# A change to a kernel

A Trainium2 kernel in Tile for eight cores. Each change is traced through the code before it is run; then its result is given, and at the end why.

## The inputs

From the reference program:

~~~python
D_MODEL = 2048
BATCH = 1
SEQ = 256
DEPTH = 1
CTX_LEN = 256
GRID_W = 64
Q_BLOCK = 128
ROPE_THETA = 10000.0
NORM_EPS = 1e-6
MLA_HEADS = 8
MLA_Q_LORA = 768
MLA_KV_LORA = 512
MLA_NOPE = 128
MLA_ROPE = 64
MLA_V = 128
GQA_HEADS = 8
GQA_KV_HEADS = 2
GQA_HEAD_DIM = 128
D_FF = 5632
CONV_W = 3
N_BRANCH = 2
KV_COLS = MLA_KV_LORA + MLA_ROPE + 2 * GQA_KV_HEADS * GQA_HEAD_DIM
Q_COLS = MLA_Q_LORA + GQA_HEADS * GQA_HEAD_DIM
GATE_COLS = N_BRANCH * D_MODEL
IN_COLS = KV_COLS + Q_COLS + GATE_COLS
KV_SPLITS = [MLA_KV_LORA, MLA_KV_LORA + MLA_ROPE, MLA_KV_LORA + MLA_ROPE + GQA_KV_HEADS * GQA_HEAD_DIM]
kernel_name = "hybrid_mla_gqa_convffn_dit_prefix"
_drawn_inputs = setup_float32
def setup_float32(seed: int = 0) -> dict:
    key = jax.random.key(0)
    ks = jax.random.split(key, 24)
    f32 = jnp.float32
    def nrm(k, shape, scale):
        return jax.random.normal(k, shape, f32) * scale
    def gain(k, shape):
        return 1.0 + 0.01 * jax.random.normal(k, shape, f32)
    L, D = DEPTH, D_MODEL
    return {
        "x": nrm(ks[0], (BATCH, SEQ, D), 1.0),
        "c": nrm(ks[1], (BATCH, D), 1.0),
        "ctx": nrm(ks[2], (BATCH, CTX_LEN, D), 1.0),
        "c_ctx": nrm(ks[3], (D,), 0.5),
        "w_ada": nrm(ks[4], (L, D, 6 * D), 0.5 * D ** -0.5),
        "b_ada": nrm(ks[5], (L, 6 * D), 0.01),
        "norm1_g": gain(ks[6], (L, D)),
        "w_in": nrm(ks[7], (L, D, IN_COLS), D ** -0.5),
        "mla_q_norm_g": gain(ks[8], (L, MLA_Q_LORA)),
        "w_q_up": nrm(ks[9], (L, MLA_Q_LORA, MLA_HEADS * (MLA_NOPE + MLA_ROPE)), MLA_Q_LORA ** -0.5),
        "mla_kv_norm_g": gain(ks[10], (L, MLA_KV_LORA)),
        "w_kv_up": nrm(ks[11], (L, MLA_KV_LORA, MLA_HEADS * (MLA_NOPE + MLA_V)), MLA_KV_LORA ** -0.5),
        "gqa_q_norm_g": gain(ks[12], (L, GQA_HEAD_DIM)),
        "gqa_k_norm_g": gain(ks[13], (L, GQA_HEAD_DIM)),
        "w_br_a": nrm(ks[14], (L, MLA_HEADS * MLA_V, D), (MLA_HEADS * MLA_V) ** -0.5),
        "w_br_b": nrm(ks[15], (L, GQA_HEADS * GQA_HEAD_DIM, D), (GQA_HEADS * GQA_HEAD_DIM) ** -0.5),
        "w_out": nrm(ks[16], (L, D, D), D ** -0.5),
        "norm2_g": gain(ks[17], (L, D)),
        "w_up": nrm(ks[18], (L, D, 2 * D_FF), D ** -0.5),
        "conv_w": nrm(ks[19], (L, CONV_W, 2 * D_FF), CONV_W ** -0.5),
        "conv_b": nrm(ks[20], (L, 2 * D_FF), 0.01),
        "w_down": nrm(ks[21], (L, D_FF, D), D_FF ** -0.5),
        "final_norm_g": gain(ks[22], (D,)),
    }
def setup_float32(seed=0):
    import zlib
    import numpy as np
    out = dict(_drawn_inputs(seed))
    spreads = {}
    factors = {'ctx': 4.397,
     'c_ctx': 3.467,
     'b_ada': 6.384,
     'norm1_g': 8.0,
     'mla_q_norm_g': 8.0,
     'w_q_up': 4.285,
     'mla_kv_norm_g': 8.0,
     'gqa_q_norm_g': 8.0,
     'gqa_k_norm_g': 8.0,
     'norm2_g': 8.0,
     'conv_b': 8.0,
     'final_norm_g': 5.664}
    for name, (base, spread) in spreads.items():
        noise = np.random.default_rng([zlib.crc32(name.encode()), seed]).standard_normal(out[name].shape)
        drawn = base * np.exp(spread * noise) if base else spread * noise
        out[name] = __import__('jax').numpy.asarray(drawn.astype(out[name].dtype))
    for name, factor in factors.items():
        out[name] = (out[name] * factor).astype(out[name].dtype)
    return out
def setup_inputs():
    return {k: jnp.asarray(v).astype(jnp.bfloat16) for k, v in setup_float32(0).items()}
~~~

## The kernel

This version passes the check below.

~~~python
import numpy as np
import ml_dtypes
import concourse.bass as bass
import concourse.tile as tile
from concourse import mybir
F32 = mybir.dt.float32
BF = mybir.dt.bfloat16
H = mybir.dt.float16
I32 = mybir.dt.int32
ACT = mybir.ActivationFunctionType
ALU = mybir.AluOpType
AX = mybir.AxisListType
P = 128
EPS = 1e-6
RG = [list(range(8))]
def input_shard_spec():
    m = ("core_a", "core_b", "hbm")
    return {
        "ctx": (None, m, None),
        "c": (None, m),
        "c_ctx": (m,),
        "w_ada": (None, m, None),
        "w_q_up": (None, None, m),
        "w_kv_up": (None, None, m),
        "w_br_a": (None, None, m),
        "w_br_b": (None, None, m),
        "w_out": (None, None, m),
        "w_down": (None, m, None),
        "final_norm_g": (m,),
    }
def _tables():
    t = np.arange(256)
    row, col = (t // 64).astype(np.float32), (t % 64).astype(np.float32)
    def cs(rot):
        half = rot // 2
        inv = np.float32(10000.0) ** (-np.arange(0, half, 2, dtype=np.float32) / np.float32(half))
        q = rot // 4
        C = np.zeros((rot, 256), np.float32)
        S = np.zeros((rot, 256), np.float32)
        R = np.zeros((rot, rot), np.float32)
        for a in range(2):
            ang = (row if a == 0 else col)[None, :] * inv[:, None]
            for pr in range(2):
                sl = slice(a * 2 * q + pr * q, a * 2 * q + pr * q + q)
                C[sl] = np.cos(ang)
                S[sl] = np.sin(ang)
            for i in range(q):
                R[a * 2 * q + i, a * 2 * q + q + i] = -1.0
                R[a * 2 * q + q + i, a * 2 * q + i] = 1.0
        return C, S, R
    Ca, Sa, Ra = cs(64)
    Cb, Sb, Rb = cs(128)
    I = np.eye(128, dtype=np.float32)
    one = np.ones((128, 128), np.float32)
    dup = np.zeros((128, 128), np.float32)
    dup[:64, :64] = np.eye(64)
    dup[:64, 64:] = np.eye(64)
    rotk = np.zeros((128, 128), np.float32)
    rotk[:64, :64] = Ra.T
    rotk[:64, 64:] = Ra.T
    blk = np.kron(np.eye(32, dtype=np.float32), np.ones((4, 4), np.float32))
    c1 = np.concatenate([I, one, blk], 1)
    c2 = np.concatenate([Rb.T, Cb, Sb, dup, rotk, np.concatenate([Ca, Sa], 0), np.concatenate([Ca, Ca], 0),
                         np.concatenate([Sa, Sa], 0)], 1)
    return c1.astype(np.float16), c2.astype(np.float16)
def kernel(tc, ins, outs):
    nc = tc.nc
    out = outs[0]
    c1np, c2np = _tables()
    c1d = nc.inline_tensor(c1np, name="const_a")
    c2d = nc.inline_tensor(c2np, name="const_b")
    sy, ve, sc, pe, gp = nc.sync, nc.vector, nc.scalar, nc.tensor, nc.gpsimd
    r_sc = sc.partition_id()
    r_pe = pe.partition_id()
    r_ve = ve.partition_id()
    r_gp = gp.partition_id()
    from contextlib import ExitStack
    with ExitStack() as es:
        es.enter_context(tc.manual_schedule(engines={mybir.EngineType.SP, mybir.EngineType.PE, mybir.EngineType.Activation}))
        sb = es.enter_context(tc.tile_pool(name="sb", bufs=1))
        ps = es.enter_context(tc.tile_pool(name="ps", bufs=1, space=bass.MemoryType.PSUM))
        wk = es.enter_context(tc.tile_pool(name="wk", bufs=2))
        def T(shape, dt, name, tag=None):
            return sb.tile(shape, dt, name=name, tag=tag or name)
        def mm_bank(name="mmb"):
            return ps.tile([P, 512], F32, name=name, tag="mm", bufs=6)
        def tr_bank(dt, n, name="trb"):
            return ps.tile([P, n], dt, name=name, tag="tr", bufs=2)
        G1 = T([P, 8224], H, "G1")
        G2 = T([P, 6240], H, "G2")
        G3 = T([P, 4160], H, "G3")
        g_ada1 = T([P, 8, 64], F32, "g_ada1")
        g_ada2 = T([P, 512], F32, "g_ada2")
        def blk(G, lo, n):
            return G[:, lo:lo + 8 * n].rearrange("p (r f) -> p r f", r=8)
        g_xn = [blk(G1, 4096 * i, 512) for i in range(2)]
        g_y = [blk(G1, 2048 * i, 256) for i in range(2)]
        g_f = [blk(G1, 4096 + 2064 * i, 258) for i in range(2)]
        g_u = blk(G2, 0, 520)
        g_c = blk(G2, 4160, 260)
        g_m = [blk(G2, 2048 * i, 256) for i in range(2)]
        g_o = [blk(G3, 2048 * i, 256) for i in range(2)]
        g_x1 = [blk(G3, 2080 * i, 260) for i in range(2)]
        g_a2, g_a5, g_ag = blk(g_ada2, 0, 16), blk(g_ada2, 128, 32), blk(g_ada2, 384, 16)
        def dep(ins_, after):
            for a in after:
                tc.add_manual_dep(ins_.ins, a.ins.name, mybir.DependencyInfo(mybir.DependencyClass.Sync, mybir.DependencyReason.DATA),
                                  reason="queue order")
        held = {"ctl": []}
        def load(dst, src, after=(), eng=None):
            i = (eng or sy).dma_start(out=dst, in_=src)
            dep(i, list(after))
            return i
        c1 = T([P, 384], H, "c1")
        xr = T([P, 2, 512], BF, "xr")
        load(xr[:, 0, :], ins["x"][0, bass.ds(r_sc * 32, 32), :].rearrange("t (q f) -> (t q) f", q=4), eng=sc)
        sc.preload_act_table_set("natural_log_exp_and_others")
        load(c1[:], c1d[:])
        load(xr[:, 1, :], ins["ctx"][0].rearrange("t (q f) -> (t q) f", q=4))
        cc_ = T([P, 2, 2], BF, "cc")
        load(cc_[:, 0, :], ins["c"][0].rearrange("(p j) -> p j", j=2))
        load(cc_[:, 1, :], ins["c_ctx"][:].rearrange("(p j) -> p j", j=2))
        wada_d = ins["w_ada"][0].rearrange("(p j) c -> p j c", j=2)
        adaw = []
        for ch in range(6):
            adaw.append(T([P, 2, 2048], BF, "adaw%d" % ch, tag=["A1", "A0", "A2", "A3", "big5", "wu0"][ch]) if ch < 2 else None)
        def load_ada(ch, after=()):
            if ch >= 2:
                adaw[ch] = T([P, 2, 2048], BF, "adaw%d" % ch, tag=["A1", "A0", "A2", "A3", "big5", "wu0"][ch])
            return load(adaw[ch][:], wada_d[:, :, ch * 2048:(ch + 1) * 2048], after)
        load_ada(1)
        load_ada(0)
        ident, ones = c1[:, 0:128], c1[:, 128:256]
        idb = T([P, P], BF, "idb")
        id32 = T([P, P], F32, "id32")
        blk32 = T([P, P], F32, "blk32")
        ve.tensor_copy(blk32[:], c1[:, 256:384])
        ve.tensor_copy(idb[:], ident)
        ve.tensor_copy(id32[:], ident)
        v1 = T([112, P], BF, "v1")
        load(v1[0:96, :], ins["b_ada"][0].rearrange("(b p) -> b p", p=P))
        load(v1[96:112, :], ins["norm1_g"][0].rearrange("(b p) -> b p", p=P))
        v2 = T([17, P], BF, "v2")
        ve.memset(v2[:], 1.0)
        r0 = 0
        voff = {}
        for n, k in (("mla_kv_norm_g", 4), ("gqa_k_norm_g", 1), ("gqa_k_norm_g", 1), (None, 2),
                     ("mla_q_norm_g", 6), (None, 2), ("gqa_q_norm_g", 1)):
            if n is not None:
                load(v2[r0:r0 + k, :], ins[n][0].rearrange("(b p) -> b p", p=P))
                voff.setdefault(n, (0, r0))
            r0 += k
        assert r0 == 17
        r_sp = sy.partition_id()
        win = ins["w_in"][0].rearrange("(j p) c -> p j c", p=P)
        wu = [T([P, 16, 256], BF, "wu0"), T([P, 16, 128], BF, "wu2"), T([P, 16, 128], BF, "wu3")]
        uc = bass.ds((r_sp // 2) * 256 + (r_sp // 4) * 64, 256)
        load(wu[0][:, 0:8], win[:, 0:8, uc])
        es.enter_context(nc.allow_low_precision(reason="fp16 activations"))
        cm = tc.collective(replica_groups=RG, sems=18, shared_outs=[G1[:], G2[:], G3[:], g_ada1[:], g_ada2[:]])
        cc = es.enter_context(cm)
        sems = list(cc.sems)
        def gather(dst, src, i, a2a=False):
            kw = dict(rearrange="R p S f -> S p R f") if a2a else dict(repeat="R p f -> S p R f")
            if src.dtype == H:
                src, d32 = src.bitcast(F32), dst.bitcast(F32)
            else:
                d32 = dst
            inc = cc.remote_dma_broadcast_einops(d32, src, remote_sem=sems[i], **kw)
            cc.wait_inc(sems[i], inc, acquire=[dst])
        epst = T([P, 3], F32, "epst")
        for i, f in enumerate((1.0, 128.0, 192.0)):
            ve.memset(epst[:, i:i + 1], EPS * f)
        def rsqrt(dst, src, scale, kind=0):
            f = (1.0, 128.0, 192.0)[kind]
            sc.activation(dst, src, ACT.Ln, bias=epst[:, kind:kind + 1], scale=scale * f)
            sc.activation(dst, dst, ACT.Exp, scale=-0.5)
        def warm(n, rhs=None):
            pw = ps.tile([P, 512], F32, name="pw", tag="tr", bufs=2)
            for _ in range(n):
                pe.matmul(pw[:, 0:256], ident, c1[:, 0:256] if rhs is None else rhs, start=True, stop=True)
        ss = T([P, 2], F32, "ss")
        dg = T([P, 2, 128], H, "dg")
        xnt = T([P, 1024], H, "xnt", tag="rbc")
        rs = T([P, 2], F32, "rs")
        px = []
        ce = T([P, 4], F32, "ce")
        ccf = cc_[:].rearrange("p v j -> p (v j)")
        sc.activation(ce[:], ccf, ACT.Exp, scale=-1.0)
        for v in (0, 1):
            sq = wk.tile([P, 512], H, name="sqx", tag="pp")
            sc.activation(sq[:], xr[:, v, :], ACT.Square, accum_out=ss[:, v:v + 1])
        pss_ = tr_bank(F32, 512, "pss_")
        pe.matmul(pss_[:, 0:2], blk32[:], ss[:], start=True, stop=True)
        rsqrt(rs[:], pss_[:, 0:2], 1.0 / 2048)
        for v in range(2):
            ve.tensor_scalar_mul(dg[:, v, :], ident, rs[:, v:v + 1])
        for v in range(2):
            pxv = mm_bank("pxv")
            for b in range(4):
                pe.matmul(pxv[:, b * 128:(b + 1) * 128], xr[:, v, b * 128:(b + 1) * 128], dg[:, v, :], start=True, stop=True)
            px.append(pxv)
        for h in range(2):
            for v in range(2):
                o = xnt[:, h * 512:(h + 1) * 512].rearrange("p (q b v t) -> p v q b t", q=2, b=4, v=2)[:, v]
                i = px[v][:].rearrange("p (b t q) -> p q b t", b=4, q=4)[:, 2 * h:2 * h + 2]
                for q in range(2):
                    if v == 0:
                        ve.tensor_copy(o[:, q], i[:, q])
                    else:
                        sc.activation(o[:, q], i[:, q], ACT.Copy)
            if h == 0:
                gather(g_xn[0], xnt[:, 0:512], 0)
        ve.tensor_scalar_add(ce[:], ce[:], 1.0)
        ve.reciprocal(ce[:], ce[:])
        sct = T([P, 2, 4], BF, "sct")
        cf = T([P, 2, 2], F32, "cf")
        ve.tensor_tensor(cf[:], cc_[:], ce[:].rearrange("p (v j) -> p v j", v=2), ALU.mult)
        ve.tensor_copy(sct[:, :, 0:2].rearrange("p j v -> p v j"), cf[:])
        ve.tensor_tensor(sct[:, :, 2:4].rearrange("p j v -> p v j"), cf[:], sct[:, :, 0:2].rearrange("p j v -> p v j"), ALU.subtract)
        pa = mm_bank("pa")
        for ch in (1, 0):
            for b in range(16):
                o = pa[:, (ch * 16 + b) * 4:(ch * 16 + b) * 4 + 4]
                for jj in range(2):
                    pe.matmul(o, adaw[ch][:, jj, b * 128:(b + 1) * 128], sct[:, jj, :], start=jj == 0, stop=jj == 1)
        ada1 = T([P, 64], F32, "ada1")
        pav = pa[:, 0:128].rearrange("p (b e v) -> p b e v", e=2, v=2)
        ve.tensor_copy(ada1[:].rearrange("p (b v) -> p b v", v=2), pav[:, :, 0])
        ve.tensor_tensor(ada1[:].rearrange("p (b v) -> p b v", v=2), ada1[:].rearrange("p (b v) -> p b v", v=2), pav[:, :, 1], ALU.add)
        gather(g_ada1[:], ada1[:], 2)
        gather(g_xn[1], xnt[:, 512:1024], 1)
        v1t = T([P, 112], F32, "v1t")
        pv = tr_bank(BF, 1024, "pv")
        pe.transpose(pv[:, 0:112], v1[:], idb[0:112, 0:112])
        ve.tensor_copy(v1t[:], pv[:, 0:112])
        v2t = T([P, 17], F32, "v2t")
        pv = tr_bank(BF, 1024, "pv2")
        pe.transpose(pv[:, 0:17], v2[:], idb[0:17, 0:17])
        ve.tensor_copy(v2t[:], pv[:, 0:17])
        vt = [v2t, None]
        def vcol(n, i=0, k=1):
            w, o = voff[n]
            return vt[w][:, o + i:o + i + k]
        s1 = T([P, 64], F32, "s1")
        got1 = ve.tensor_reduce(s1[:], g_ada1[:].rearrange("p r c -> p c r"), AX.X, ALU.add)
        load(wu[0][:, 8:16], win[:, 8:16, uc], after=[got1])
        load(wu[1][:], win[:, :, bass.ds((1 - r_sp // 6) * (r_sp * 128 + 576) + 512, 128)], after=[got1])
        c2 = T([P, 640], H, "c2")
        load(c2[:], c2d[:, 0:640])
        rotg, gC, gS = c2[:, 0:128], c2[:, 128:384], c2[:, 384:640]
        load(wu[2][:], win[:, :, bass.ds(r_sp * 128 + 1856, 128)])
        warm(22)
        vl = T([63, P], BF, "vl")
        ve.memset(vl[:], 0.0)
        a0 = r_sp * 704
        for k in range(4):
            voff["cv%d" % k] = (1, 11 * k)
        for r0, c0, n, w in ((0, 0, 5, 128), (6, 5632, 5, 128), (5, 640, 1, 64), (5, 5632 + 640, 1, 64)):
            p0 = 64 if c0 == 5632 + 640 else 0
            load(vl[33 + r0:33 + r0 + n, p0:p0 + w], ins["conv_b"][0][bass.ds(a0 + c0, n * w)].rearrange("(b p) -> b p", p=w))
            for k in range(3):
                load(vl[11 * k + r0:11 * k + r0 + n, p0:p0 + w], ins["conv_w"][0, k][bass.ds(a0 + c0, n * w)].rearrange("(b p) -> b p", p=w))
        load(vl[45:61, :], ins["norm2_g"][0].rearrange("(b p) -> b p", p=P))
        load(vl[61:63, :], ins["final_norm_g"][:].rearrange("(b p) -> b p", p=P))
        voff["norm2_g"], voff["fg"] = (1, 45), (1, 61)
        am = T([P, 2, 32], F32, "am")
        s1v = s1[:].rearrange("p (b v) -> p v b", v=2)
        for v in range(2):
            ve.tensor_tensor(am[:, v, 16:32], s1v[:, v, 0:16], v1t[:, 0:16], ALU.add)
            ve.tensor_tensor(am[:, v, 0:16], s1v[:, v, 16:32], v1t[:, 16:32], ALU.add)
            ve.scalar_tensor_tensor(am[:, v, 0:16], am[:, v, 0:16], 1.0, v1t[:, 96:112], ALU.add, ALU.mult)
        z = T([P, 16, 512], H, "z")
        for j in range(16):
            gx = g_xn[j // 8].rearrange("p r (j v t) -> p j v r t", j=8, v=2)[:, j % 8]
            for v in (0, 1):
                o = z[:, j, 0:256] if v == 1 else z[:, j, 256:512]
                o = o.rearrange("p (r t) -> p r t", r=8)
                if v == 1 and j in (4, 7, 10, 13):
                    gp.tensor_scalar(o, gx[:, v], am[:, v, j:j + 1], am[:, v, 16 + j:17 + j], ALU.mult, ALU.add)
                elif v == 0 or j in (2, 14):
                    ve.tensor_scalar(o, gx[:, v], am[:, v, j:j + 1], am[:, v, 16 + j:17 + j], ALU.mult, ALU.add)
                else:
                    sc.activation(o, gx[:, v], ACT.Identity, bias=am[:, v, 16 + j:17 + j], scale=am[:, v, j:j + 1])
        half = pe.snap((r_pe % 2) * 256)
        lat6 = pe.snap(256 - (r_pe // 6) * (1 - r_pe // 7) * 256)
        def stats(pstile, dstbuf):
            sq = wk.tile([P, 256], H, name="sq", tag="sq")
            sc.activation(sq[:], pstile[:, 0:256], ACT.Square)
            pt = tr_bank(F32, 512, "pst")
            for t in range(2):
                pe.matmul(pt[:, t:t + 1], sq[:, t * 128:(t + 1) * 128], ones[:, 0:1], start=True, stop=True)
            return ve.tensor_copy(dstbuf, pt[:, 0:2])
        ug = T([P, 3], F32, "ug")
        ve.tensor_copy(ug[:, 0:2], v2t[:, bass.ds(ve.snap((r_ve // 2) * 2 + voff["mla_kv_norm_g"][1]), 2)])
        ve.tensor_copy(ug[:, 2:3], v2t[:, bass.ds(ve.snap(r_ve + voff["mla_q_norm_g"][1]), 1)])
        su = T([P, 520], H, "su01")
        pus = [mm_bank("pu") for _ in range(2)]
        for j in range(16):
            for i in range(2):
                pe.matmul(pus[i][:, 0:256], wu[0][:, j, i * 128:(i + 1) * 128], z[:, j, bass.ds(half, 256)], start=j == 0, stop=j == 15)
        pc = mm_bank("pc")
        for j in range(16):
            if j == 6:
                for i in range(2):
                    done_u = ve.tensor_scalar_mul(su[:, i * 256:(i + 1) * 256], pus[i][:, 0:256], ug[:, i:i + 1])
                    stats(pus[i], su[:, 512 + 4 * i:516 + 4 * i].bitcast(F32))
                gather(g_u, su[:], 3)
            pe.matmul(pc[:, 0:256], wu[1][:, j, :], z[:, j, bass.ds(lat6, 256)], start=j == 0, stop=j == 15)
        pq = mm_bank("pq")
        for j in range(16):
            pe.matmul(pq[:, 0:256], wu[2][:, j, :], z[:, j, 256:512], start=j == 0, stop=j == 15)
        suc = T([P, 260], H, "suc")
        done_c = ve.tensor_scalar_mul(suc[:, 0:256], pc[:, 0:256], ug[:, 2:3])
        stats(pc, suc[:, 256:260].bitcast(F32))
        gather(g_c, suc[:], 4)
        wkv = T([P, 4, 256], BF, "wkv")
        load(wkv[:], ins["w_kv_up"][0].rearrange("(j p) c -> p j c", p=P), after=[done_c])
        wq = T([P, 6, 192], BF, "wq")
        prev = [load(wq[:], ins["w_q_up"][0].rearrange("(j p) c -> p j c", p=P))]
        c3 = T([P, 1024], H, "c3")
        load(c3[:], c2d[:, 640:1664])
        dupk, rotk = c3[0:64, 0:128], c3[0:64, 128:256]
        tq, kC, kS = [c3[:, 256 + 256 * i:512 + 256 * i] for i in range(3)]
        wg = [None, None]
        for b in (1, 0):
            wg[b] = T([P, 16, 256], BF, "wg%d" % b)
            prev.append(load(wg[b][:], win[:, :, bass.ds(r_sp * 256 + 2880 + 2048 * b, 256)], after=prev[-1:] if b else prev[-2:-1]))
        wbr = [None, None]
        for b, n in ((1, "w_br_b"), (0, "w_br_a")):
            wbr[b] = T([P, 8, 256], BF, "wbr%d" % b)
            prev.append(load(wbr[b][:], ins[n][0].rearrange("(j p) c -> p j c", p=P), after=prev[-2:-1]))
        wo = T([P, 16, 256], BF, "wo", tag="wu0")
        load_wo = (load(wo[:], ins["w_out"][0].rearrange("(j p) c -> p j c", p=P), ))
        prev.append(load_wo)
        xd = T([P, 2, 256], BF, "xd")
        load(xd[:], ins["x"][0].rearrange("(t p) d -> p t d", p=P)[:, :, bass.ds(r_sp * 256, 256)])
        prev.append(load_ada(2, after=prev[-2:-1]))
        prev.append(load_ada(3, after=prev[-2:-1]))
        load4 = load_ada(4)
        prev.append(load4)
        vlt = T([P, 63], F32, "vlt")
        vt[1] = vlt
        qbs = T([P, 2], F32, "qbs")
        stats(pq, qbs[:])
        qg = T([P, 256], H, "qg")
        ve.tensor_scalar_mul(qg[:], pq[:, 0:256], vcol("gqa_q_norm_g"))
        rsqrt(qbs[:], qbs[:], 1.0 / 128, 1)
        pr = mm_bank("pr")
        pe.matmul(pr[:, 0:256], rotg, qg[:], start=True, stop=True)
        qbr = T([P, 256], H, "qbr")
        tmp = wk.tile([P, 256], F32, name="ropet", tag="f32t", bufs=4)
        ve.tensor_tensor(tmp[:], pr[:, 0:256], gS, ALU.mult)
        ve.tensor_tensor(qbr[:], qg[:], gC, ALU.mult)
        ve.tensor_tensor(qbr[:], qbr[:], tmp[:], ALU.add)
        warm(10)
        def bcast_rows(col, n, name):
            pb = mm_bank(name)
            for t in range(n):
                pe.matmul(pb[:, t * 128:(t + 1) * 128], col[:, t:t + 1].to_broadcast([P, P]), id32[:], start=True, stop=True)
            return pb
        def bcast_sums(col, name):
            hl = T([P, 2, 4], BF, "hl" + name)
            ve.tensor_copy(hl[:, 0], col[:])
            ve.tensor_tensor(hl[:, 1], col[:], hl[:, 0], ALU.subtract)
            def mm():
                pb = mm_bank(name)
                for t in range(4):
                    for e in range(2):
                        pe.matmul(pb[:, t * 128:(t + 1) * 128], hl[:, e, t:t + 1].to_broadcast([P, P]), idb[:], start=e == 0, stop=e == 1)
                return pb
            return mm
        so = T([P, 2, 256], H, "so")
        kvh = ve.snap((r_ve // 4) * 256)
        kvs = ve.snap((r_ve // 4) * 4 + 512)
        kvg = gp.snap((r_gp // 4) * 256)
        kvp = pe.snap((r_pe // 4) * 256)
        gst = g_u[:, :, 512:520].bitcast(F32)
        es2 = ExitStack()
        es2.enter_context(tc.manual_schedule(engines={mybir.EngineType.DVE}))
        rk = T([P, 4], F32, "rk")
        ve.tensor_copy(rk[:].rearrange("p (h t) -> p h t", h=2), g_u[:, 4:6, bass.ds(kvs, 4)].bitcast(F32))
        bg = bcast_sums(rk, "pbg")
        rkv = T([P, 4], F32, "rkv")
        t8 = T([P, 2, 4], F32, "t8")
        ve.tensor_tensor(t8[:], gst[:, 0:2], gst[:, 2:4], ALU.add)
        ve.tensor_tensor(rkv[:].rearrange("p (h t) -> p h t", h=2), t8[:, :, 0:2], t8[:, :, 2:4], ALU.add)
        vraw = T([P, 2, 256], H, "vraw")
        gp.tensor_copy(vraw[:], g_u[:, 6:8, bass.ds(kvg, 256)])
        prg = mm_bank("prg")
        pe.matmul(prg[:, 0:256], rotg, g_u[:, 5, bass.ds(kvp, 256)], start=True, stop=True)
        bk = bcast_sums(rkv, "pbk")
        pbg = bg()
        pbk = bk()
        rkb = T([P, 512], F32, "rkb")
        rsqrt(rkb[:], pbg[:], 1.0 / 128)
        rkvb = T([P, 512], F32, "rkvb", tag="rbc")
        rsqrt(rkvb[:], pbk[:], 1.0 / 512)
        kg = T([P, 256], H, "kg")
        t1 = wk.tile([P, 256], F32, name="ropet", tag="f32t", bufs=4)
        t2 = wk.tile([P, 256], F32, name="ropeu", tag="f32u")
        ve.tensor_tensor(t2[:], g_u[:, 5, bass.ds(kvh, 256)], gC, ALU.mult)
        ve.tensor_tensor(t1[:], prg[:, 0:256], gS, ALU.mult)
        ve.tensor_tensor(kg[:], t1[:], t2[:], ALU.add)
        def ckv(i, h=None):
            s = g_u[:, 2 * (i // 2):2 * (i // 2) + 2, (i % 2) * 256:(i % 2) * 256 + 256]
            return s if h is None else s[:, h]
        sb_ = []
        for qt in range(2):
            pss = mm_bank("pssb")
            q_ = qbr[:, qt * 128:(qt + 1) * 128]
            pe.matmul(pss[:, 0:256], q_, g_u[:, 4, bass.ds(kvp, 256)], start=True, stop=True)
            pe.matmul(pss[:, 256:512], q_, kg[:], start=True, stop=True)
            sb_.append(pss)
        pk = mm_bank("pk")
        for i in range(4):
            pe.matmul(pk[:].rearrange("p (h t) -> p h t", h=2), wkv[:, i, 0:128], ckv(i), start=i == 0, stop=i == 3)
        def row_max(pss, rscale, qt, nm, cols=None):
            mx = wk.tile([P, 1], F32, name="mx", tag="mx" + nm)
            if cols is None:
                ve.tensor_reduce(mx[:], pss[:], AX.X, ALU.max)
            else:
                ve.tensor_tensor_reduce(pss[:], pss[:], cols, 1.0, -3.0e38, ALU.mult, ALU.max, mx[:])
            ve.scalar_tensor_tensor(mx[:], mx[:], -1.0, rscale[:, qt:qt + 1], ALU.mult, ALU.mult)
            return mx
        def expo(pss, rscale, qt, nm, mx):
            pp = wk.tile([P, 512], H, name="pp", tag="pp" if nm == "a" else "ppb")
            sm = wk.tile([P, 1], F32, name="sm", tag="sm" + nm)
            sc.activation(pp[:], pss[:], ACT.Exp, bias=mx[:], scale=rscale[:, qt:qt + 1], accum_out=sm[:])
            return pp, sm
        def inv(sm, nm):
            ve.reciprocal(sm[:], sm[:])
            di = wk.tile([P, 128], H, name="di", tag="di" + nm)
            ve.tensor_scalar_mul(di[:], ident, sm[:])
            return di
        def turn(pT, pp, di, qt, on_act):
            pt = mm_bank("ppt")
            for kt in range(4):
                pe.matmul(pt[:, kt * 128:(kt + 1) * 128], pp[:, kt * 128:(kt + 1) * 128], di[:], start=True, stop=True)
            o, i = pT[:, :, qt * 128:(qt + 1) * 128], pt[:].rearrange("p (k q) -> p k q", k=4)
            if on_act:
                sc.activation(o, i, ACT.Copy)
            else:
                ve.tensor_copy(o, i)
        def av(vtl, pT, osl):
            po = mm_bank("po")
            for kt in range(4):
                pe.matmul(po[:, 0:256], vtl[:, kt, :], pT[:, kt, :], start=kt == 0, stop=kt == 3)
            return ve.tensor_copy(osl, po[:, 0:256])
        mxb = [row_max(sb_[qt], qbs, qt, "b", rkb[:]) for qt in range(2)]
        eb = [expo(sb_[qt], qbs, qt, "b", mxb[qt]) for qt in range(2)]
        kn = T([P, 512], H, "kn")
        ve.tensor_tensor(kn[:], pk[:], rkvb[:], ALU.mult)
        dib = [inv(eb[qt][1], "b") for qt in range(2)]
        pvt = tr_bank(H, 1024, "pvt")
        for t in range(4):
            pe.transpose(pvt[:, t * 128:(t + 1) * 128], vraw[:, t // 2, (t % 2) * 128:(t % 2) * 128 + 128], ident)
        vb = T([P, 4, 128], H, "vb")
        sc.activation(vb[:], pvt[:, 0:512].rearrange("p (k q) -> p k q", k=4), ACT.Copy)
        rq = T([P, 2], F32, "rq")
        ve.tensor_reduce(rq[:], g_c[:, 0:6, 256:260].bitcast(F32).rearrange("p i t -> p t i"), AX.X, ALU.add)
        rsqrt(rq[:], rq[:], 1.0 / 768, 2)
        pd = mm_bank("pd")
        pe.matmul(pd[:].rearrange("p (h t) -> p h t", h=2), dupk, g_c[0:64, 6:8, 0:256], start=True, stop=True)
        prk = mm_bank("prk")
        pe.matmul(prk[:, 0:256], rotk, g_c[0:64, 7, 0:256], start=True, stop=True)
        wqr = T([P, 6, 128], BF, "wqr")
        gp.tensor_copy(wqr[:, :, 0:64], wq[:, :, 128:192])
        for a in range(2):
            gp.tensor_scalar_mul(wqr[:, :, 64 + a * 32:80 + a * 32], wq[:, :, 128 + a * 32 + 16:128 + a * 32 + 32], -1.0)
            gp.tensor_copy(wqr[:, :, 80 + a * 32:96 + a * 32], wq[:, :, 128 + a * 32:128 + a * 32 + 16])
        pqn = mm_bank("pqn")
        for i in range(6):
            pe.matmul(pqn[:, 0:256], wq[:, i, 0:128], g_c[:, i, 0:256], start=i == 0, stop=i == 5)
        pqr = mm_bank("pqr")
        for i in range(6):
            pe.matmul(pqr[:, 0:256], wqr[:, i, :], g_c[:, i, 0:256], start=i == 0, stop=i == 5)
        t1 = wk.tile([P, 256], F32, name="ropet", tag="f32t", bufs=4)
        t2 = wk.tile([P, 256], F32, name="ropeu", tag="f32u")
        kp = T([P, 512], H, "kp")
        ve.tensor_tensor(t2[:], pd[:, 256:512], kC, ALU.mult)
        ve.tensor_tensor(t1[:], prk[:, 0:256], kS, ALU.mult)
        ve.tensor_tensor(kp[:, 256:512], t1[:], t2[:], ALU.add)
        sc.activation(kp[:, 0:256], pd[:, 0:256], ACT.Copy)
        qn = T([P, 256], H, "qn")
        sc.activation(qn[:], pqn[:, 0:256], ACT.Copy)
        qp = T([P, 256], H, "qp")
        ve.tensor_tensor(qp[:], pqr[:, 0:256], tq, ALU.mult)
        pTb = T([P, 4, 256], H, "pTb")
        for qt in range(2):
            turn(pTb, eb[qt][0], dib[qt], qt, True)
        rsqrt(rkv[:], rkv[:], 1.0 / 512)
        sa_ = []
        for qt in range(2):
            pss = mm_bank("pssa")
            for n, (qq, kk) in enumerate(((qn, kn), (qp, kp))):
                pe.matmul(pss[:], qq[:, qt * 128:(qt + 1) * 128], kk[:], start=n == 0, stop=n == 1)
            sa_.append(pss)
        av(vb, pTb, so[:, 1, :])
        gather(g_o[1], so[:, 1, :], 5)
        pvv = mm_bank("pvv")
        for t in range(4):
            for i in range(4):
                pe.matmul(pvv[:, t * 128:(t + 1) * 128], ckv(i, t // 2)[:, (t % 2) * 128:(t % 2) * 128 + 128], wkv[:, i, 128:256], start=i == 0, stop=i == 3)
        mxa = [row_max(sa_[qt], rq, qt, "a") for qt in range(2)]
        ea = [expo(sa_[qt], rq, qt, "a", mxa[qt]) for qt in range(2)]
        dia = [inv(ea[qt][1], "a") for qt in range(2)]
        va = T([P, 4, 128], H, "va")
        ve.tensor_tensor(va[:], pvv[:].rearrange("p (t d) -> p t d", t=4), rkv[:].unsqueeze(2).to_broadcast([P, 4, 128]), ALU.mult)
        gates = T([P, 2, 2, 256], H, "gates")
        pgs = {}
        def gate_mm(b, m):
            pg = mm_bank("pg")
            for j in range(16):
                pe.matmul(pg[:, 0:256], wg[b][:, j, m * 128:(m + 1) * 128], z[:, j, 256:512], start=j == 0, stop=j == 15)
            pgs[b, m] = pg
        def gate_act(b, m):
            return sc.activation(gates[:, b, m, :], pgs[b, m][:, 0:256], ACT.Tanh, scale=0.5)
        pTa = T([P, 4, 256], H, "pTa")
        turn(pTa, ea[0][0], dia[0], 0, True)
        turn(pTa, ea[1][0], dia[1], 1, True)
        av(va, pTa, so[:, 0, :])
        gather(g_o[0], so[:, 0, :], 6)
        es2.close()
        gate_mm(1, 0)
        sc.preload_act_table_set("exp_and_others")
        hold_o = gate_act(1, 0)
        dep(load_wo, [hold_o])
        gate_mm(1, 1)
        gate_act(1, 1)
        sm_ = T([P, 2, 256], H, "smrg")
        tbs = []
        def br(b, m):
            pb = mm_bank("pbr")
            for h in range(8):
                pe.matmul(pb[:, 0:256], wbr[b][:, h, m * 128:(m + 1) * 128], g_o[b][:, h, :], start=h == 0, stop=h == 7)
            return pb
        for m in range(2):
            pb = br(1, m)
            tb = wk.tile([P, 256], F32, name="tb", tag="f32u")
            ve.scalar_tensor_tensor(tb[:], gates[:, 1, m, :], 1.0, pb[:, 0:256], ALU.add, ALU.mult)
            tbs.append(tb)
        for m in range(2):
            gate_mm(0, m)
            gate_act(0, m)
        sc.preload_act_table_set("natural_log_exp_and_others")
        done_m = []
        for m in range(2):
            pb = br(0, m)
            ta = wk.tile([P, 256], F32, name="ta", tag="f32t", bufs=4)
            ve.scalar_tensor_tensor(ta[:], gates[:, 0, m, :], 1.0, pb[:, 0:256], ALU.add, ALU.mult)
            done_m.append(ve.tensor_tensor(sm_[:, m, :], ta[:], tbs[m][:], ALU.add))
            gather(g_m[m], sm_[:, m, :], 9 + m)
        dep(load4, done_m[1:])
        late = T([P, 4096], F32, "late", tag="z")
        xT = late[:, 3072:3584].rearrange("p (m t) -> p m t", m=2)
        pxt = tr_bank(BF, 1024, "pxt")
        for m in range(2):
            for t in range(2):
                pe.transpose(pxt[:, m * 256 + t * 128:m * 256 + t * 128 + 128], xd[:, t, m * 128:(m + 1) * 128], idb[:])
        ve.tensor_copy(xT, pxt[:, 0:512].rearrange("p (m t) -> p m t", m=2))
        ada2 = T([P, 64], F32, "ada2")
        def ada_chunk(ch):
            pa2 = tr_bank(F32, 512, "pa2")
            for b in range(16):
                for jj in range(2):
                    pe.matmul(pa2[:, b:b + 1], adaw[ch][:, jj, b * 128:(b + 1) * 128], sct[:, jj, 0:1], start=jj == 0, stop=jj == 1)
            return ve.tensor_copy(ada2[:, (ch - 2) * 16:(ch - 1) * 16], pa2[:, 0:16])
        m2 = T([P, 64], F32, "m2")
        a2 = T([P, 16], F32, "a2")
        sh2 = m2[:, 16:32]
        g12 = T([P, 2, 2], F32, "g12")
        r2 = ve.snap(r_ve * 2)
        def ada_sum(lo, hi, g):
            ve.tensor_reduce(m2[:, lo:hi], g.rearrange("p r c -> p c r"), AX.X, ALU.add)
            ve.tensor_tensor(m2[:, lo:hi], m2[:, lo:hi], v1t[:, 32 + lo:32 + hi], ALU.add)
        ada_chunk(2)
        gather(g_a2, ada2[:, 0:16], 7)
        ada_chunk(3)
        ada_sum(0, 16, g_a2)
        ve.tensor_scalar_mul(g12[:, 0, :], m2[:, 0:16][:, bass.ds(r2, 2)], 0.5)
        wup = []
        wupd = ins["w_up"][0].rearrange("(j p) c -> p j c", p=P)
        def load_up(q, after):
            t = T([P, 4, 1408], BF, "wup%d" % q, tag="A%d" % q)
            js = slice(4 * q, 4 * q + 4)
            l1 = load(t[:, :, 0:704], wupd[:, js, bass.ds(r_sp * 704, 704)], after=after)
            load(t[:, :, 704:768], wupd[:, js, bass.ds(r_sp * 704 + 5632 + 640, 64)])
            l2 = load(t[:, :, 768:1408], wupd[:, js, bass.ds(r_sp * 704 + 5632, 640)])
            wup.append(t)
            return l1, l2
        l1, _ = load_up(0, prev[-1:])
        l1, l2 = load_up(1, [l1, done_m[1]])
        ada_chunk(4)
        warm(12)
        x1 = late[:, 2560:3072].rearrange("p (m t) -> p m t", m=2)
        sx = T([P, 2, 260], H, "sx1")
        sqx = []
        for m in range(2):
            po = mm_bank("pwo")
            for jj in range(2):
                for R in range(8):
                    pe.matmul(po[:, 0:256], wo[:, 2 * R + jj, m * 128:(m + 1) * 128], g_m[jj][:, R, :],
                              start=R + jj == 0, stop=R == 7 and jj == 1)
            done_x = ve.scalar_tensor_tensor(x1[:, m, :], po[:, 0:256], g12[:, 0, m:m + 1], xT[:, m, :], ALU.mult, ALU.add)
            sq = wk.tile([P, 256], H, name="sq", tag="sq")
            sc.activation(sq[:], x1[:, m, :], ACT.Square)
            ve.tensor_copy(sx[:, m, 0:256], x1[:, m, :])
            sqx.append(sq)
            if m == 0:
                continue
            for n in range(2):
                pt = tr_bank(F32, 512, "pts")
                for t in range(2):
                    pe.matmul(pt[:, t:t + 1], sqx[n][:, t * 128:(t + 1) * 128], ones[:, 0:1], start=True, stop=True)
                ve.tensor_copy(sx[:, n, 256:260].bitcast(F32), pt[:, 0:2])
                gather(g_x1[n], sx[:, n, :], 11 + n)
        gather(g_a5, ada2[:, 16:48], 8)
        ada_sum(16, 48, g_a5)
        load_up(2, [l1, done_x])
        _, l2 = load_up(3, [l2])
        load_ada(5)
        wdn = []
        wd01 = T([P, 2, 2048], BF, "wdn01", tag="wu0")
        wdt = [wd01[:, 0], wd01[:, 1]] + [T([P, 2048], BF, "wdn%d" % k, tag=["wu2", "wu3", "wbr0", "wbr1"][k - 2])[:] for k in range(2, 6)]
        for k in (2, 3, 4, 5, 0, 1):
            n = 128 if k < 5 else 64
            load(wdt[k][0:n, :], ins["w_down"][0, k * 128:k * 128 + n, :])
        pv = tr_bank(BF, 1024, "pvl")
        pe.transpose(pv[:, 0:63], vl[:], idb[0:63, 0:63])
        ve.tensor_copy(vlt[:], pv[:, 0:63])
        ve.scalar_tensor_tensor(a2[:], m2[:, 32:48], 1.0, vcol("norm2_g", 0, 16), ALU.add, ALU.mult)
        x1n = late[:, 1536:2048].rearrange("p (t d) -> p t d", t=2)
        pxn = mm_bank("pxn")
        for t in range(2):
            for m in range(2):
                pe.transpose(pxn[:, t * 256 + m * 128:t * 256 + m * 128 + 128], x1[:, m, t * 128:(t + 1) * 128], id32[:])
        sc.activation(x1n, pxn[:].rearrange("p (t d) -> p t d", t=2), ACT.Copy)
        pfg = bcast_rows(vcol("fg", 0, 2), 2, "pfg")
        fgb = late[:, 2048:2304]
        sc.activation(fgb, pfg[:, 0:256], ACT.Copy)
        r2p = T([P, 2, 2], F32, "r2p")
        r2n = T([P, 2], F32, "r2n")
        for m in range(2):
            ve.tensor_reduce(r2p[:, m, :], g_x1[m][:, :, 256:260].bitcast(F32).rearrange("p i t -> p t i"), AX.X, ALU.add)
        ve.tensor_tensor(r2n[:], r2p[:, 0, :], r2p[:, 1, :], ALU.add)
        rsqrt(r2n[:], r2n[:], 1.0 / 2048)
        warm(20)
        pb2 = bcast_rows(r2n, 2, "pb2")
        r2b = T([P, 256], F32, "r2b")
        ve.tensor_copy(r2b[:], pb2[:, 0:256])
        z2 = T([P, 16, 256], H, "z2", tag="wg0")
        warm(6)
        for j in range(16):
            zt = wk.tile([P, 256], F32, name="zt", tag="f32t", bufs=4)
            ve.scalar_tensor_tensor(zt[:], g_x1[j % 2][:, j // 2, 0:256], a2[:, j:j + 1], r2b[:], ALU.mult, ALU.mult)
            sc.activation(z2[:, j, :], zt[:], ACT.Identity, bias=sh2[:, j:j + 1])
        hT = T([P, 6, 256], H, "hT")
        abuf = {}
        def conv_a(m, pu):
            t1 = wk.tile([P, 256], F32, name="cv", tag="f32t", bufs=4)
            o = t1[:]
            c = [vcol("cv%d" % k, m) for k in range(4)]
            sc.activation(o, pu[:, 0:256], ACT.Identity, bias=c[3], scale=c[1])
            ve.scalar_tensor_tensor(o[:, 1:256], pu[:, 0:255], c[0], o[:, 1:256], ALU.mult, ALU.add)
            ve.scalar_tensor_tensor(o[:, 0:255], pu[:, 1:256], c[2], o[:, 0:255], ALU.mult, ALU.add)
            return o
        def conv_b(m, o):
            if m <= 5:
                a = late[:, m * 256:m * 256 + 256]
                n = 128 if m < 5 else 64
                sc.activation(a[0:n, :], o[0:n, :], ACT.Tanh, scale=0.5)
                ve.scalar_tensor_tensor(a[0:n, :], a[0:n, :], 1.0, o[0:n, :], ALU.add, ALU.mult)
                abuf[m] = a
                if m == 5:
                    b = wk.tile([64, 256], F32, name="cvb", tag="cvb", bufs=1)
                    sc.activation(b[:], o[64:128, :], ACT.Copy)
                    ve.tensor_tensor(hT[0:64, 5, :], a[0:64, :], b[:], ALU.mult)
            else:
                ve.tensor_tensor(hT[:, m - 6, :], abuf[m - 6], o, ALU.mult)
        sc.preload_act_table_set("exp_and_others")
        banks = {m: mm_bank("pup") for m in range(6)}
        for j in range(16):
            for m in range(6):
                pe.matmul(banks[m][:, 0:256], wup[j // 4][:, j % 4, m * 128:(m + 1) * 128], z2[:, j, :], start=j == 0, stop=j == 15)
        ada_chunk(5)
        gather(g_ag, ada2[:, 48:64], 17)
        for m in range(6, 11):
            banks[m] = tr_bank(F32, 512, "pup6") if m == 6 else mm_bank("pup")
            for j in range(16):
                pe.matmul(banks[m][:, 0:256], wup[j // 4][:, j % 4, m * 128:(m + 1) * 128], z2[:, j, :], start=j == 0, stop=j == 15)
        prev_o = None
        for m in range(11):
            o = conv_a(m, banks[m])
            if m > 0:
                conv_b(m - 1, prev_o)
            prev_o = o
        conv_b(10, prev_o)
        syb = T([P, 2, 8, 256], H, "syb", tag="big5")
        ofb = T([P, 2, 2048], BF, "ofb", tag="wg1")
        ks = (0, 1, 2, 3, 5, 4)
        def down(py, k, c, tt):
            n = 128 if k < 5 else 64
            pe.matmul(py[:], hT[0:n, k, tt * 128:(tt + 1) * 128], wdt[k][0:n, c * 512:(c + 1) * 512], start=k == ks[0], stop=k == ks[-1])
        def evac(py, c, tt):
            dst = syb[:, tt, 2 * c:2 * c + 2, :].rearrange("p s f -> p (s f)")
            if c == 3 and tt == 1:
                sc.activation(dst[:, 0:256], py[:, 0:256], ACT.Copy)
                ve.tensor_copy(dst[:, 256:512], py[:, 256:512])
            elif c % 2:
                ve.tensor_copy(dst, py[:])
            else:
                sc.activation(dst, py[:], ACT.Copy)
        py = [mm_bank("py") for c in range(4)]
        for k in ks:
            for c in range(4):
                down(py[c], k, c, 0)
        for c in range(4):
            evac(py[c], c, 0)
        gather(g_y[0], syb[:, 0], 13, a2a=True)
        sc.preload_act_table_set("natural_log_exp_and_others")
        for c in range(4):
            py = mm_bank("py")
            for k in ks:
                down(py, k, c, 1)
            evac(py, c, 1)
        ada_sum(48, 64, g_ag)
        ve.tensor_scalar_mul(g12[:, 1, :], m2[:, 48:64][:, bass.ds(r2, 2)], 0.5)
        pg2 = bcast_rows(g12[:, 1, :], 2, "pg2")
        g2b = late[:, 2304:2560]
        sc.activation(g2b, pg2[:, 0:256], ACT.Copy)
        gather(g_y[1], syb[:, 1], 14, a2a=True)
        sf = T([P, 2, 258], H, "sf")
        x2 = late[:, 3584:4096].rearrange("p (t d) -> p t d", t=2)
        for tt in range(2):
            pz = mm_bank("pz")
            for R in range(8):
                pe.matmul(pz[:, 0:256], ident, g_y[tt][:, R, :], start=R == 0, stop=R == 7)
            ve.tensor_tensor(x2[:, tt, :], pz[:, 0:256], g2b, ALU.mult)
            ve.tensor_tensor(x2[:, tt, :], x2[:, tt, :], x1n[:, tt, :], ALU.add)
            sq = wk.tile([P, 256], H, name="sq", tag="sq")
            sc.activation(sq[:], x2[:, tt, :], ACT.Square, accum_out=sf[:, tt, 256:258].bitcast(F32))
            ve.tensor_tensor(sf[:, tt, 0:256], x2[:, tt, :], fgb, ALU.mult)
            gather(g_f[tt], sf[:, tt, :], 15 + tt)
        for tt in range(2):
            rf = wk.tile([P, 1], F32, name="rf", tag="rf")
            ve.tensor_reduce(rf[:], g_f[tt][:, :, 256:258].bitcast(F32).rearrange("p i t -> p t i"), AX.X, ALU.add)
            rsqrt(rf[:], rf[:], 1.0 / 2048)
            of = ofb[:, tt].rearrange("p (r d) -> p r d", r=8)
            ve.tensor_scalar_mul(of, g_f[tt][:, :, 0:256], rf[:])
            sy.dma_start(out=out[0, tt * 128:(tt + 1) * 128, :], in_=ofb[:, tt])
~~~

## The check

Each version is built for the chip and then run in the instruction-level simulator with its race detector on. The run must end, and the outputs must be finite and agree with the reference within bounds. A version can fail by a data race, a semaphore race, a deadlock, NaN or inf, wrong values, a read of memory that it has not written, or a refusal by the build. The simulator fills memory that was never written with NaN and refuses most reads of bytes that still belong to an earlier tile. Tile gives a tile its slot at its first write; tiles of one tag take their slots in the order in which the code first writes them, while other ready work may be reordered; a deadlock over slots is found when the kernel is built.

## Change 1, to the kernel above

~~~diff
--- before.py
+++ after.py
@@ -251,19 +251,6 @@
         rotg, gC, gS = c2[:, 0:128], c2[:, 128:384], c2[:, 384:640]
         load(wu[2][:], win[:, :, bass.ds(r_sp * 128 + 1856, 128)])
         warm(22)
-        vl = T([63, P], BF, "vl")
-        ve.memset(vl[:], 0.0)
-        a0 = r_sp * 704
-        for k in range(4):
-            voff["cv%d" % k] = (1, 11 * k)
-        for r0, c0, n, w in ((0, 0, 5, 128), (6, 5632, 5, 128), (5, 640, 1, 64), (5, 5632 + 640, 1, 64)):
-            p0 = 64 if c0 == 5632 + 640 else 0
-            load(vl[33 + r0:33 + r0 + n, p0:p0 + w], ins["conv_b"][0][bass.ds(a0 + c0, n * w)].rearrange("(b p) -> b p", p=w))
-            for k in range(3):
-                load(vl[11 * k + r0:11 * k + r0 + n, p0:p0 + w], ins["conv_w"][0, k][bass.ds(a0 + c0, n * w)].rearrange("(b p) -> b p", p=w))
-        load(vl[45:61, :], ins["norm2_g"][0].rearrange("(b p) -> b p", p=P))
-        load(vl[61:63, :], ins["final_norm_g"][:].rearrange("(b p) -> b p", p=P))
-        voff["norm2_g"], voff["fg"] = (1, 45), (1, 61)
         am = T([P, 2, 32], F32, "am")
         s1v = s1[:].rearrange("p (b v) -> p v b", v=2)
         for v in range(2):
@@ -303,8 +290,8 @@
         for j in range(16):
             if j == 6:
                 for i in range(2):
-                    done_u = ve.tensor_scalar_mul(su[:, i * 256:(i + 1) * 256], pus[i][:, 0:256], ug[:, i:i + 1])
-                    stats(pus[i], su[:, 512 + 4 * i:516 + 4 * i].bitcast(F32))
+                    ve.tensor_scalar_mul(su[:, i * 256:(i + 1) * 256], pus[i][:, 0:256], ug[:, i:i + 1])
+                    done_u = stats(pus[i], su[:, 512 + 4 * i:516 + 4 * i].bitcast(F32))
                 gather(g_u, su[:], 3)
             pe.matmul(pc[:, 0:256], wu[1][:, j, :], z[:, j, bass.ds(lat6, 256)], start=j == 0, stop=j == 15)
         pq = mm_bank("pq")
@@ -315,7 +302,7 @@
         stats(pc, suc[:, 256:260].bitcast(F32))
         gather(g_c, suc[:], 4)
         wkv = T([P, 4, 256], BF, "wkv")
-        load(wkv[:], ins["w_kv_up"][0].rearrange("(j p) c -> p j c", p=P), after=[done_c])
+        load(wkv[:], ins["w_kv_up"][0].rearrange("(j p) c -> p j c", p=P), after=[done_u])
         wq = T([P, 6, 192], BF, "wq")
         prev = [load(wq[:], ins["w_q_up"][0].rearrange("(j p) c -> p j c", p=P))]
         c3 = T([P, 1024], H, "c3")
@@ -326,6 +313,18 @@
         for b in (1, 0):
             wg[b] = T([P, 16, 256], BF, "wg%d" % b)
             prev.append(load(wg[b][:], win[:, :, bass.ds(r_sp * 256 + 2880 + 2048 * b, 256)], after=prev[-1:] if b else prev[-2:-1]))
+        vl = T([11, 4, P], BF, "vl")
+        a0 = r_sp * 704
+        for m0, c0, n, w in ((0, 0, 5, 128), (6, 5632, 5, 128), (5, 640, 1, 64), (5, 5632 + 640, 1, 64)):
+            p0 = 64 if c0 == 5632 + 640 else 0
+            load(vl[m0:m0 + n, 0:3, p0:p0 + w], ins["conv_w"][0][:, bass.ds(a0 + c0, n * w)].rearrange("k (b p) -> b k p", p=w))
+            load(vl[m0:m0 + n, 3, p0:p0 + w], ins["conv_b"][0][bass.ds(a0 + c0, n * w)].rearrange("(b p) -> b p", p=w))
+        vn = T([18, P], BF, "vn")
+        load(vn[0:16, :], ins["norm2_g"][0].rearrange("(b p) -> b p", p=P))
+        load(vn[16:18, :], ins["final_norm_g"][:].rearrange("(b p) -> b p", p=P))
+        voff["norm2_g"], voff["fg"] = (1, 64), (1, 80)
+        def tap(k, m):
+            return vlt[:, 16 * k + m:16 * k + m + 1]
         wbr = [None, None]
         for b, n in ((1, "w_br_b"), (0, "w_br_a")):
             wbr[b] = T([P, 8, 256], BF, "wbr%d" % b)
@@ -339,7 +338,7 @@
         prev.append(load_ada(3, after=prev[-2:-1]))
         load4 = load_ada(4)
         prev.append(load4)
-        vlt = T([P, 63], F32, "vlt")
+        vlt = T([P, 82], F32, "vlt")
         vt[1] = vlt
         qbs = T([P, 2], F32, "qbs")
         stats(pq, qbs[:])
@@ -519,13 +518,13 @@
         pTa = T([P, 4, 256], H, "pTa")
         turn(pTa, ea[0][0], dia[0], 0, True)
         turn(pTa, ea[1][0], dia[1], 1, True)
-        av(va, pTa, so[:, 0, :])
+        done_o = av(va, pTa, so[:, 0, :])
         gather(g_o[0], so[:, 0, :], 6)
         es2.close()
         gate_mm(1, 0)
         sc.preload_act_table_set("exp_and_others")
-        hold_o = gate_act(1, 0)
-        dep(load_wo, [hold_o])
+        gate_act(1, 0)
+        dep(load_wo, [done_o])
         gate_mm(1, 1)
         gate_act(1, 1)
         sm_ = T([P, 2, 256], H, "smrg")
@@ -627,8 +626,11 @@
             n = 128 if k < 5 else 64
             load(wdt[k][0:n, :], ins["w_down"][0, k * 128:k * 128 + n, :])
         pv = tr_bank(BF, 1024, "pvl")
-        pe.transpose(pv[:, 0:63], vl[:], idb[0:63, 0:63])
-        ve.tensor_copy(vlt[:], pv[:, 0:63])
+        for k in range(4):
+            pe.transpose(pv[:, 16 * k:16 * k + 11], vl[:, k, :], idb[0:11, 0:11])
+        pe.transpose(pv[:, 64:82], vn[:], idb[0:18, 0:18])
+        ve.tensor_copy(vlt[:, 0:64].rearrange("p (k m) -> p k m", k=4)[:, :, 0:11], pv[:, 0:64].rearrange("p (k m) -> p k m", k=4)[:, :, 0:11])
+        ve.tensor_copy(vlt[:, 64:82], pv[:, 64:82])
         ve.scalar_tensor_tensor(a2[:], m2[:, 32:48], 1.0, vcol("norm2_g", 0, 16), ALU.add, ALU.mult)
         x1n = late[:, 1536:2048].rearrange("p (t d) -> p t d", t=2)
         pxn = mm_bank("pxn")
@@ -660,7 +662,7 @@
         def conv_a(m, pu):
             t1 = wk.tile([P, 256], F32, name="cv", tag="f32t", bufs=4)
             o = t1[:]
-            c = [vcol("cv%d" % k, m) for k in range(4)]
+            c = [tap(k, m) for k in range(4)]
             sc.activation(o, pu[:, 0:256], ACT.Identity, bias=c[3], scale=c[1])
             ve.scalar_tensor_tensor(o[:, 1:256], pu[:, 0:255], c[0], o[:, 1:256], ALU.mult, ALU.add)
             ve.scalar_tensor_tensor(o[:, 0:255], pu[:, 1:256], c[2], o[:, 0:255], ALU.mult, ALU.add)
~~~

### Trace

1. The hunks in order.
 - Hunk 1 removes the [63,128] tile `vl`, its memset, its row loads and the `cv0..cv3` offsets.
 - Hunk 2 makes `done_u` the return value of `stats` instead of the scaled copy.
 - Hunk 3 lets the `wkv` load wait for `done_u`, not `done_c`.
 - Hunk 4 adds `vl` as [11,4,128], `vn` as [18,128], merged loads, new offsets 64 and 80, and `tap`, between the `wg` and `wbr` loads on SP.
 - Hunk 5 widens `vlt` from 63 to 82 columns.
 - Hunk 6 binds `load_wo` to `done_o` (the DVE copy of `av`) instead of the gate activation.
 - Hunk 7 replaces one transpose by five into the bank `pvl`, and one copy by two.
 - Hunk 8 reads the taps through `tap`.

2. Is every byte of `vl` written without the memset? The tuples are (m0, n, w): (0,5,128), (6,5,128), (5,1,64) at p0=0 and (5,1,64) at p0=64. Partitions 0-4 and 6-10 get 128 columns, partition 5 gets columns 0-63 and 64-127. Each tuple writes planes 0:3 from `conv_w` and plane 3 from `conv_b`. All 11x4x128 elements are covered, none twice. `vn` gets rows 0:16 and 16:18, so all 18. Closed.

3. Do the merged DMAs have matching shapes? `ins["conv_w"][0][:, bass.ds(a0 + c0, n * w)]` is [3, n*w]; `"k (b p) -> b k p"` gives [n,3,w] with p contiguous. The destination `vl[m0:m0+n, 0:3, p0:p0+w]` is [n,3,w], with partitions in dim 0 only, which is the form the Trainium skill's SBUF page requires. For core 7, a0=4928: the last read of the first tuple is 4928+640=5568, of the third 5632, of the second 4928+5632+640=11200, of the fourth 4928+6272+64=11264, exactly the row length 2*5632. In bounds.

4. Are the old names still needed? `voff["cv%d"]` was read only in `conv_a`, which now uses `tap`. `a0` is used only inside the moved block. `tap` closes over `vlt`, which is assigned at `vlt = T([P, 82], F32, "vlt")` before `conv_a` runs. `prev` gets no new entries, so all its slices `prev[-2:-1]` name the same loads. Closed.

5. The transposes. `pe.transpose(pv[:, 16 * k:16 * k + 11], vl[:, k, :], idb[0:11, 0:11])` takes an [11,128] BF input with an 11x11 identity and gives [128,11] BF. The starts are columns 0, 16, 32, 48: bytes 0, 32, 64, 96, all word-aligned. The count 11 is odd; the Trainium skill's PSUM page says that a 2-byte transpose then pairs the last element with zero in the next half-word, here column 16k+11. Does that overwrite anything? The next output starts at 16k+16, so no. `vn` fills 64:82, an even 18. Bits cleared by each transpose do not matter, as nothing accumulates in this tile.

6. Unwritten columns. The first copy takes `[:, :, 0:11]` of four groups of 16 on both sides, so PSUM columns 16k+11..15 are not read and `vlt` 16k+11..15 stay unwritten. `tap(k, m)` has m from 0 to 10: columns 0, 26 (k=1, m=10), 58 at most. `norm2_g` reads 64:80 and `fg` reads 80:82, all written by the second copy. The index meaning holds: plane k, partition m becomes column 16k+m; k=3 is the bias, as in `bias=c[3]`. Values agree with the old 11k+m layout.

7. Ordering of these reads. The transposes read `vl` and `vn` after their DMAs through Tile's dependencies; the DVE copies read the bank after PE writes it, and the scalar reads follow the copies by the same tracking. VectorE reads of BF from PSUM are legal, and the outputs are F32 in SBUF.

8. `done_u`. After the loop over i the name holds the `stats` copy for `pus[1]`, a DVE instruction. It is traced before the `wkv` load and depends on ACT, PE and DVE work and no SP load after `wkv`. `wkv` has its own tag with no earlier tile, so loading it before `done_c` overwrites nothing. No cycle: `wu[2]` and the rest of its inputs sit ahead of it on SP.

9. `load_wo`. The printed expression `(load(wo[:], ..., ))` has its trailing comma inside `load`, so it is an instruction and not a tuple; `dep` can read `.ins`. `av` returns `ve.tensor_copy(...)`, so `done_o` also has `.ins`.

10. Can SP, in program order, lock at `load_wo`? Behind it are `xd`, `ada2`, `ada3`, `ada4` and later loads. Does `done_o` need one of them? It needs `va`, `pTa`, and before these `kn`, `qn`, `kp`, `rq`: made from `wkv`, `wq`, `c3`, gathers 3 and 4, all ahead of `load_wo` in the code. `xd` is first read by the `pxt` transposes and `ada2` by `ada_chunk(2)`, both later on PE. No cycle. The `wo` slot `wu0` has its earlier readers in the `pus` matmuls, long before. The queue that issues a gather is not printed; gather 6 only reads what `done_o` writes, after it.

11. Space in SBUF. Growth: `vl` 256 to 1024 B, `vn` 256 B, `vlt` 252 to 328 B. Bytes per partition before the change:
 - G tiles and `g_ada`: 16448+12480+8320+2048+2048 = 41344.
 - `c1` to `v2`: 4616, total 45960.
 - `A0..A3` at 11264 each: 45056, total 91016.
 - `big5`, `wu0`, `wu2`, `wu3`: 24576, total 115592.
 - `epst` to `am`, with `rbc`, `c2` and old `vl`: 5456, total 121048.
 - `z`: 16384, total 137432.
 - `ug` to `qbr`, with both `wg` and `wbr`: 34856, total 172288.
 - `so` to `sf`: 25320, total 197608.
 - `wk`: 2048+2048+1024+4096+2048 for the wide tags, 2088 for `mx`, `sm`, `di`, `cvb`, `rf`: 13352, total 210960.

12. Padding to 32 B adds 440 for the small `sb` tiles (old `vlt` included) and 280 for `mx`, `sm` and `rf`: 720, total 211680. The growth padded is 768 + 256 + 96 (`vlt` 256 to 352) = 1120, total 212800. The limit from the Trainium skill's SBUF page is 224 KiB less 16 KiB, about 208 KiB. It leaves almost nothing. It fits on this count, but small allocations of the builder or of `tc.collective` are not printed and could exceed what is left.

13. Pools and PSUM: `pvl` stays a `tr` tile of 1024 BF columns, one bank; no tag order changes, since `vl` and `vn` have their own tags with one tile each.

14. Weighing. No ordering, value, or unwritten-read fault was found. The riskiest new access is the odd-count transpose, closed by the copy's `[:, :, 0:11]` and the stride of 16. The remaining risk is space: almost nothing free by the sum. The forecast is a pass, with a build refusal for space as the only serious alternative.

Verdict before the run: it passes the check (chance of passing: 82 in 100).

### Result

The version passed the check.

## Why change 1 passed

A near version read memory that it had not written, or went out of bounds:

~~~text
concourse.bass_interp.WorkerFailure: Worker process crashed during simulation: 1 (exit code 1), 2 (exit code 1), 3 (exit code 1), 4 (exit code 1), 5 (exit code 1), 6 (exit code 1), 7 (exit code 1), 8 (exit code 1)
Worker 1 raised ValueError: vl_461: access pattern [[640, 3], [1, 640]] at element offset 0, with 2-byte elements, spans bytes [0, 1280) of each partition, counted from the tensor's first byte there, but the tensor's bytes there are [0, 256). On trn2 a run past the end does not wrap into the next partition: it lands on whatever is allocated after the tensor in the same one. Keep the access inside the tensor, or allocate one tensor that covers the whole range
[cut]
~~~

From that version to this one:

~~~diff
--- before.py
+++ after.py
@@ -314,23 +314,16 @@
             wg[b] = T([P, 16, 256], BF, "wg%d" % b)
             prev.append(load(wg[b][:], win[:, :, bass.ds(r_sp * 256 + 2880 + 2048 * b, 256)], after=prev[-1:] if b else prev[-2:-1]))
-        vl = T([63, P], BF, "vl")
-        ve.memset(vl[:], 0.0)
+        vl = T([11, 4, P], BF, "vl")
         a0 = r_sp * 704
-        for m0, r0, c0, n, w in ((0, 0, 0, 5, 128), (6, 18, 5632, 5, 128), (5, 15, 640, 1, 64), (5, 15, 5632 + 640, 1, 64)):
+        for m0, c0, n, w in ((0, 0, 5, 128), (6, 5632, 5, 128), (5, 640, 1, 64), (5, 5632 + 640, 1, 64)):
             p0 = 64 if c0 == 5632 + 640 else 0
-            load(vl[r0:r0 + 3 * n, p0:p0 + w].rearrange("(k b) p -> k b p", k=3),
-                 ins["conv_w"][0][:, bass.ds(a0 + c0, n * w)].rearrange("k (b p) -> k b p", p=w))
-            load(vl[33 + m0:33 + m0 + n, p0:p0 + w], ins["conv_b"][0][bass.ds(a0 + c0, n * w)].rearrange("(b p) -> b p", p=w))
-        load(vl[45:61, :], ins["norm2_g"][0].rearrange("(b p) -> b p", p=P))
-        load(vl[61:63, :], ins["final_norm_g"][:].rearrange("(b p) -> b p", p=P))
-        voff["norm2_g"], voff["fg"] = (1, 45), (1, 61)
+            load(vl[m0:m0 + n, 0:3, p0:p0 + w], ins["conv_w"][0][:, bass.ds(a0 + c0, n * w)].rearrange("k (b p) -> b k p", p=w))
+            load(vl[m0:m0 + n, 3, p0:p0 + w], ins["conv_b"][0][bass.ds(a0 + c0, n * w)].rearrange("(b p) -> b p", p=w))
+        vn = T([18, P], BF, "vn")
+        load(vn[0:16, :], ins["norm2_g"][0].rearrange("(b p) -> b p", p=P))
+        load(vn[16:18, :], ins["final_norm_g"][:].rearrange("(b p) -> b p", p=P))
+        voff["norm2_g"], voff["fg"] = (1, 64), (1, 80)
         def tap(k, m):
-            if k == 3:
-                c = 33 + m
-            elif m < 5:
-                c = 5 * k + m
-            else:
-                c = 15 + k if m == 5 else 12 + 5 * k + m
-            return vlt[:, c:c + 1]
+            return vlt[:, 16 * k + m:16 * k + m + 1]
         wbr = [None, None]
         for b, n in ((1, "w_br_b"), (0, "w_br_a")):
@@ -346,5 +339,5 @@
         load4 = load_ada(4)
         prev.append(load4)
-        vlt = T([P, 63], F32, "vlt")
+        vlt = T([P, 82], F32, "vlt")
         vt[1] = vlt
         qbs = T([P, 2], F32, "qbs")
@@ -634,6 +627,9 @@
             load(wdt[k][0:n, :], ins["w_down"][0, k * 128:k * 128 + n, :])
         pv = tr_bank(BF, 1024, "pvl")
-        pe.transpose(pv[:, 0:63], vl[:], idb[0:63, 0:63])
-        ve.tensor_copy(vlt[:], pv[:, 0:63])
+        for k in range(4):
+            pe.transpose(pv[:, 16 * k:16 * k + 11], vl[:, k, :], idb[0:11, 0:11])
+        pe.transpose(pv[:, 64:82], vn[:], idb[0:18, 0:18])
+        ve.tensor_copy(vlt[:, 0:64].rearrange("p (k m) -> p k m", k=4)[:, :, 0:11], pv[:, 0:64].rearrange("p (k m) -> p k m", k=4)[:, :, 0:11])
+        ve.tensor_copy(vlt[:, 64:82], pv[:, 64:82])
         ve.scalar_tensor_tensor(a2[:], m2[:, 32:48], 1.0, vcol("norm2_g", 0, 16), ALU.add, ALU.mult)
         x1n = late[:, 1536:2048].rearrange("p (t d) -> p t d", t=2)
~~~

The easiest place to break is the merged `conv_w` load: one DMA must deliver three taps for several blocks. The Trainium skill's SBUF and DMA pages give the rule: an SBUF operand's partitions come from dim 0 alone, and later dims step inside the partition's row.

The near version kept the tap index on partitions, with `vl[r0:r0 + 3 * n, p0:p0 + w].rearrange("(k b) p -> k b p", k=3)`. For the first tuple (n=5, w=128) dim 0 stepped 5 rows, 640 elements. The b and p dims became one run of 640 two-byte elements, 1280 bytes, in a row of 256. The message prints exactly `[[640, 3], [1, 640]]`, `[0, 1280)` and `[0, 256)`.

Here `vl = T([11, 4, P], BF, "vl")` puts taps in the free dimension. `vl[m0:m0 + n, 0:3, p0:p0 + w]` with `"k (b p) -> b k p"` steps one partition in dim 0 and ends within the 1024-byte row.

The four tuples write all of partitions 0 to 10, so the removed memset is not missed. Four transposes place plane k at column 16k. The copy through `[:, :, 0:11]` skips columns 16k+11 to 16k+15, and `16 * k + m` reads at most column 58; the norm gains sit at 64 to 81.

On a chip. No chip run of this version is shown, and a pass in the simulator leaves that open.

The trace in hindsight. The forecast was right. Step 3 decided it: it tested the merged destination against the dim-0 rule, which is what the near version broke. Steps 2, 5 and 6 closed the coverage, the odd transposes and the tap indices.

Step 8 is false in "`wu[2]` and the rest of its inputs": `done_u` comes from `pus`, which reads `wu[0]`; `wu[2]` feeds only `pq`, whose matmuls come later on PE. The no-cycle finding stands.

The byte sums recount: 210960, padded 211680, plus 1120 gives 212800 against about 208 KiB, almost nothing left. The pass settles step 12's doubt that unprinted allocations might exceed this. Step 10 left the gather's issuing queue open; no deadlock occurred.

When several small DMA loads are merged into one, write out the SBUF side's step and count per dimension: dim 0 alone selects partitions and every later dim must stay inside the tile's row, so an extra index that dim 0 cannot walk in one even step belongs in the free dimension.
